# A change to a kernel

A Trainium2 kernel in raw Bass. Each change is traced through the code before it is run; then its result is given, and at the end why.

## The inputs

From the reference program:

~~~python
D_MODEL = 1024
BATCH = 1
SEQ = 256
DEPTH = 2
GROUP_WIDTH = D_MODEL // 4
HEAD_DIM = 64
N_FOX_HEADS = GROUP_WIDTH // HEAD_DIM
N_DIL_HEADS = GROUP_WIDTH // HEAD_DIM
N_DIFF_HEADS = GROUP_WIDTH // HEAD_DIM
DIFF_HALF = HEAD_DIM // 2
S5_CH = 16
S5_GROUPS = GROUP_WIDTH // S5_CH
S5_STATE = 64
BLOCK = 128
DIL_PAIRS = ((128, 1), (512, 4), (2048, 16))
REL_BUCKETS = 32
REL_MAX_EXACT = REL_BUCKETS // 2
REL_MAX_DIST = 2048
N_KEYS = 128
N_EXPERTS = N_KEYS * N_KEYS
PEER_HEADS = 8
PEER_TOPK = 16
PEER_QDIM = 256
PEER_CHUNK = 128
RMS_EPS = 1e-6
SPLIT_SIZES = [GROUP_WIDTH, GROUP_WIDTH, GROUP_WIDTH, N_FOX_HEADS,
               GROUP_WIDTH, GROUP_WIDTH, GROUP_WIDTH,
               GROUP_WIDTH, GROUP_WIDTH, GROUP_WIDTH,
               GROUP_WIDTH]
SPLIT_POINTS = [int(v) for v in np.cumsum(SPLIT_SIZES)[:-1]]
IN_WIDTH = int(sum(SPLIT_SIZES))
kernel_name = "hybrid_fox_dilated_diff_s5_peer"
~~~

The reference program's inputs, by name, type and shape:

~~~text
x: float32 [1, 256, 1024]
w_in: float32 [2, 1024, 2564]
b_forget: float32 [2, 4]
w_out: float32 [2, 1024, 1024]
norm_mix: float32 [2, 1024]
norm_ffn: float32 [2, 1024]
fox_q_norm: float32 [2, 64]
fox_k_norm: float32 [2, 64]
dil_q_norm: float32 [2, 64]
dil_k_norm: float32 [2, 64]
diff_q_norm: float32 [2, 32]
diff_k_norm: float32 [2, 32]
diff_lambda: float32 [2, 4, 32]
diff_out_norm: float32 [2, 64]
rel_bias: float32 [32, 8]
s5_a_re: float32 [2, 16, 64]
s5_a_im: float32 [2, 16, 64]
s5_log_dt: float32 [2, 16]
s5_b_re: float32 [2, 16, 64, 16]
s5_b_im: float32 [2, 16, 64, 16]
s5_c_re: float32 [2, 16, 16, 64]
s5_c_im: float32 [2, 16, 16, 64]
s5_d: float32 [2, 16, 16]
s5_glu_w: float32 [2, 256, 256]
s5_glu_b: float32 [2, 256]
peer_wq: float32 [2, 1024, 2048]
peer_keys: float32 [2, 8, 2, 128, 128]
peer_u: float32 [2, 16384, 1024]
peer_v: float32 [2, 16384, 1024]
~~~

## The kernel

This version passes the check below. Parts that the changes do not touch are left out, as marked.

~~~python
import math
from contextlib import ExitStack
import numpy as np
import concourse.bass as bass
from concourse import mybir
ALU = mybir.AluOpType
ACT = mybir.ActivationFunctionType
AX = mybir.AxisListType.X
F32 = mybir.dt.float32
U32 = mybir.dt.uint32
P = 128
D = 1024
SEQ = 256
NB = SEQ // P
DEPTH = 2
KC = D // P
GW = D // 4
HD = 64
NH = GW // HD
DH = HD // 2
S5_G, S5_C, S5_N = 16, 16, 64
NJ = S5_G * S5_N // P
BUCKETS, MAX_EXACT, MAX_DIST = 32, 16, 2048
NK = 128
NE = NK * NK
PH, TOPK = 8, 16
HP = 2 * PH
SLOTS = PH * TOPK
EPS = 1e-6
NEG = -1.0e30
RING_G = 4
HELD = 2 * RING_G
RING = 10
PASSES = DEPTH * NB
HALVES = SLOTS // RING_G
IN_SPLIT = [GW, GW, GW, NH, GW, GW, GW, GW, GW, GW, GW]
IN_ORDER = [7, 10, 8, 9, 1, 2, 0, 3, 5, 6, 4]
IN_W = sum(IN_SPLIT)
SU, FF = 3 * GW, 4 * GW
ZQ_W = FF + NH
KV_W = IN_W - ZQ_W
KEYS, VALS = 0, 3 * GW
BANK_CUTS = [0, 512, 1024, 1536, 1796, 2308, IN_W]
FIRST_CUTS = (0, 1024, 1796, IN_W)
WIN_SLOTS = 3
WIN_AT = 2560
GROUPS = (2, 2, 0, 1)
KEY_GROUPS = (2, 0, 1)
KEYS_DONE = (5, 8, 11)
OUT_CUTS = (0, 2, 4, 6, KC)
R_FQ, R_FK, R_DQ, R_DK = 0, 64, 128, 192
R_CQ, R_CK = 256, 288
R_CO = 320
R_BF = 384
R_LAM = 388
R_LC = 516
R_SD = 520
R_GB = 776
R_W = 1032
C_ID, C_GAIN = 0, 128
C_REST = C_GAIN + 2 * DEPTH * KC
C_TRI, C_ONE, C_MASK, C_TAU = C_REST, C_REST + 128, C_REST + 256, C_REST + 384
C_HM2, C_HM4, C_IOTA = C_REST + 512, C_REST + 514, C_REST + 518
C_FLIP = C_REST + 534
C_W = C_FLIP + 128
S_AR, S_AI, S_DT = 0, 8, 16
S_BR, S_BI = 24, 24 + NJ * S5_C
S_CR = S_BI + NJ * S5_C
S_CI = S_CR + GW
S_W = S_CI + GW
TWO_PI = 2.0 * math.pi
PI_A = 6.28125
PI_B = 0.0019340515136718750
PI_C = TWO_PI - PI_A - PI_B
ROUND = 12582912.0
def bc(ap, axis, n):
    dims = [list(d) for d in ap.ap]
    dims.insert(axis, [0, n])
    return bass.AP(ap.tensor, ap.offset, dims)
def rep(ap, n):
    return bass.AP(ap.tensor, ap.offset, [list(ap.ap[0]), [0, n]])
class Order:
    def __init__(self, eng, sem):
        self.eng, self.sem, self.n = eng, sem, 0
    def __call__(self, ins):
        ins.then_inc(self.sem, 1)
        self.n += 1
        self.eng.wait_ge(self.sem, self.n)
    def free(self, ins):
        ins.then_inc(self.sem, 1)
        self.n += 1
    def join(self):
        self.eng.wait_ge(self.sem, self.n)
def plan_steps():
    project = [[f"project {k}", f"project {k + 1}"] for k in range(0, KC, 2)]
    start = [["rows 0", "square 0"], ["mean 0", "project 0", "project 1"], ["project 2"], ["project 3", "project 4"],
             ["project 5"], ["row", "project 6", "project 7", "z"]]
    middle = [["s5 in", "lam", "qk sums"],
              ["bu", "qk scale 0"],
              ["keys 0", "turn back 0"],
              ["logits 0", "softmax 0", "turn back 1"],
              ["logits 2", "differ 0", "scan 0"],
              ["weights 0", "keys 1", "softmax 1", "scan 1"],
              ["heads 0", "logits 4", "differ 1", "qk scale 1"],
              ["weights 1", "logits 5", "softmax 2", "turn on 0"],
              ["keys 2", "weights 2", "heads 1", "inverse 2", "turn on 1"],
              ["heads 2", "logits 6", "co sums"],
              ["logits 7", "y 0", "softmax 3", "co scale"],
              ["weights 3", "y 1", "s5 out", "inverse 3"],
              ["heads 3", "gate rows"],
              ["glu", "mixed rows 0"],
              ["out 0", "gated"],
              ["mixed rows 1", "out 1"],
              ["out 2"],
              ["out 3"],
              ["rows 1", "square 1", "gain"],
              ["query 0", "mean 1"]]
    search = [["score 0", "query 1", "best 0"], ["score 1", "query 2", "best 1"], ["score 2", "query 3", "pairs 0"],
              ["score 3", "ids 0"], ["best 2"], ["best 3"]]
    spread = [["pairs 1"], [], ["ids 1"], [], ["pairs 2"], [], [], ["ids 2"], [], [], ["pairs 3"], [], [], ["ids 3"]]
    tail = [["pairs 1"], ["ids 1"], ["pairs 2"], ["ids 2"], ["pairs 3"], ["ids 3"]]
    mix = start + middle + search
    assert len(mix) <= HALVES
    plan = []
    def do(names, n):
        for name in names:
            word = name.rsplit(" ", 1)
            if word[-1].isdigit():
                plan.append((word[0], n, int(word[1])))
            else:
                plan.append((name, n, 0))
    first = [["steps 0", "rows 0", "lines", "square 0", "phases 0", "sines 0", "mean 0", "tables 0"],
             ["columns 0", "columns 1", "columns 2", "columns 3", "z 0"],
             ["columns 4", "s5 in", "qk sums 1", "turned 0", "row", "columns 5", "bu", "qk scale 2", "lam"],
             ["keys 0", "columns 6", "columns 7", "turn back 0", "z 1", "next square"],
             ["logits 0", "softmax 0", "next rows", "turn back 1"],
             ["logits 2", "differ 0", "qk sums 2", "next mean", "scan 0"],
             ["columns 8", "weights 0", "softmax 1", "qk scale 3", "scan 1"],
             ["columns 9", "heads 0", "columns 10", "keys 1", "columns 11", "differ 1", "z 2", "qk sums 3", "turn on 0"],
             ["weights 1", "logits 4", "logits 5", "next columns 0", "next columns 1", "qk scale 1", "softmax 2", "turn on 1"],
             ["keys 2", "next columns 2", "weights 2", "heads 1", "next columns 3", "inverse 2"],
             ["heads 2", "logits 6", "co sums"],
             ["logits 7", "y 0", "next columns 4", "softmax 3", "steps 1", "co scale", "phases 1", "angles 0"],
             ["weights 3", "y 1", "next columns 5", "s5 out", "inverse 3", "angles 1"],
             ["heads 3", "gate rows", "angles 2"],
             ["glu", "angles 3", "mixed rows 0"],
             ["out 0", "gated", "angles 4", "sines 1", "mixed rows 1", "out 1", "out 2", "tables 1", "out 3"],
             ["next columns 6", "rows 1", "next columns 7", "next z", "square 1", "gain", "query 4", "turned 1", "mean 1", "score 4"],
             ["quick 0", "best 4", "pairs 4", "query 5", "score 5", "query 1", "score 1", "ids 4", "query 2", "score 2", "best 5", "pairs 5",
              "query 3", "score 3"]]
    for names in first:
        do(names, 0)
    inner = [["ids 5", "best 1"], ["rows 0", "best 2"], ["best 3"],
             ["project 0", "project 1", "project 2", "pairs 1", "ids 1"],
             ["project 3", "project 4", "project 5", "pairs 2", "ids 2"],
             ["row", "project 6", "project 7", "pairs 3", "ids 3", "z"]]
    for n in range(PASSES):
        if n == 0:
            own = [[name for name in names if name.split()[0] in ("best", "pairs", "ids")] for names in inner]
            mixing = [[name for name in names if name.split()[0] not in ("best", "pairs", "ids")] for names in inner] + middle + search
        else:
            own = tail if n + 1 < PASSES else spread
            mixing = mix if n + 1 < PASSES else []
        assert len(mixing) <= HALVES
        for i in range(HALVES):
            if n == PASSES - 1 and i == 0:
                plan.append(("h out", n, 0))
            plan.append(("dots", n, i))
            plan.append(("weigh", n, i))
            if i == 0 and n:
                plan.append(("gathered", n - 1, 0))
            if i == 0:
                plan.append(("rows of v", n, i))
            if i < len(own):
                do(own[i], n)
            if i < len(mixing):
                do(mixing[i], n + 1)
            if i:
                plan.append(("rows of v", n, i))
    plan.append(("gathered", PASSES - 1, 0))
    return plan
def trunk(nc, x_in, w_in, w_out, row_in, gain_ffn, s5_in, glu_w, peer_wq, keys_t, table_uv,
          rel_bias, const_in, bucket_in, out):
    ctx = ExitStack()
    with ctx:
        def sb(name, shape, dt=F32):
            return ctx.enter_context(nc.sbuf_tensor(name, shape, dt))
        def sem(name):
            return ctx.enter_context(nc.semaphore(name))
        ring = sb("ring", [P, RING, 2 * D])
        W = sb("W", [P, 16384])
        x = sb("x", [P, NB, D])
        h = sb("h", [P, NB, D])
        hT = sb("hT", [P, KC, P])
        zkv = sb("zkv", [P, NB, KV_W])
        bias = sb("bias", [P, 2 * NH, SEQ])
        cst = sb("cst", [P, C_W])
        row = sb("row", [P, R_W])
        s5t = sb("s5t", [P, 3072])
        small = sb("small", [P, 416])
        mags = sb("mags", [P, DEPTH, NJ])
        ids = sb("ids", [P, NB, SLOTS], U32)
        gates = sb("gates", [P, NB, SLOTS])
        dots = sb("dots", [P, HELD])
        acts = sb("acts", [P, HELD])
        weights = sb("weights", [P, HELD])
        diag = sb("diag", [P, HELD, P])
        key_rows = sb("key_rows", [P, HP * NK])
        win = W[:, WIN_AT:WIN_AT + WIN_SLOTS * IN_W].rearrange("p (k n) -> p k n", n=IN_W)
        wout_halves = [W[:, c0:c0 + 4096].rearrange("p (k n) -> p k n", k=KC // 2) for c0 in (8192, 4096)]
        wq_first = W[:, 12288:16384].rearrange("p (k n) -> p k n", k=KC)
        wq_slots = [W[:, 2560 + 4096 * i:6656 + 4096 * i].rearrange("p (k n) -> p k n", k=KC) for i in range(2)]
        ring_u, ring_v = ring[:, :, 0:D], ring[:, :, D:2 * D]
        pool = ring[:, :, :].rearrange("p a d -> p (a d)")
        wq_early = pool[:, 16384:20480].rearrange("p (k n) -> p k n", k=KC)
        def wq_at(n, i):
            if i == 0:
                return wq_first
            return wq_early if n == 0 and i == 1 else wq_slots[i % 2]
        first_at = [t.rearrange("p (k n) -> p k n", k=KC) for t in (
            W[:, 8192:16384], pool[:, 0:KC * (FIRST_CUTS[2] - FIRST_CUTS[1])],
            pool[:, 8192:8192 + KC * (FIRST_CUTS[3] - FIRST_CUTS[2])])]
        T = W[:, 0:8192]
        ident, tri = cst[:, C_ID:C_ID + P], cst[:, C_TRI:C_TRI + P]
        triones = cst[:, C_TRI:C_TRI + 2 * P]
        flip = cst[:, C_FLIP:C_FLIP + P]
        ones, causal = cst[:, C_ONE:C_ONE + P], cst[:, C_MASK:C_MASK + P]
        hm2, hm4 = cst[:, C_HM2:C_HM2 + 2], cst[:, C_HM4:C_HM4 + 4]
        mixed = h
        def zq_of(n):
            return h[:, n % NB, :]
        def by(ap, n):
            return ap.rearrange("p (n k) -> p n k", k=n)
        cosT, sinT = by(s5t[:, 0:1024], P), by(s5t[:, 1024:2048], P)
        bT = by(s5t[:, 2048:2560], P)
        cR, cI = s5t[:, 2560:2816], s5t[:, 2816:3072]
        pbuf = by(T[:, 0:1024], SEQ)
        um = by(T[:, 0:1024], P)
        pT = by(T[:, 1024:2048], P)
        qm = T[:, 2048:3072]
        kT = T[:, 3072:3584].rearrange("p (i k) -> p i k", k=SEQ)
        ybuf, sbuf, gT = T[:, 3584:3840], T[:, 3840:4096], T[:, 1024:1280]
        s5a, s5b, s5c, s5d = [by(T[:, 4096 + 1024 * i:5120 + 1024 * i], P) for i in range(4)]
        sq = T[:, 4096:5632].rearrange("p (a n) -> p a n", a=2)
        sq_first = pool[:, 14336:14848].rearrange("p (a n) -> p a n", a=2)
        gain_f, gain_rows = T[0:1, 1024:2048], T[:, 1024:2048]
        co_sq, skip = T[:, 7168:7424], T[:, 7424:7680]
        v16, i16f, best = by(T[:, 0:256], TOPK), by(T[:, 256:512], TOPK), by(T[:, 512:640], TOPK)
        posf, idf = T[:, 640:768], [T[:, 768:896], T[:, 896:1024]]
        i16, pos = by(T[:, 1024:1280].bitcast(U32), TOPK), by(T[:, 1280:1408].bitcast(U32), TOPK)
        posd = T[:, 1408:1536].bitcast(U32)
        cand = by(T[:, 1536:2048], 2 * P)
        hit = T[:, 2048:2560].rearrange("p (n k a) -> p n k a", k=TOPK, a=TOPK)
        kts, z_f = by(key_rows[:, :], NK), small[:, 412:416]
        qts, sc2 = by(W[:, 10752:11776], P), by(W[:, 11776:12288], NK)
        next_hT = diag
        mix_rstd, ffn_rstd = [small[:, 8 + b:9 + b] for b in range(NB)], [small[:, 408 + b:409 + b] for b in range(NB)]
        def gain_cols(n, i):
            c0 = C_GAIN + (2 * (n // NB) + i) * KC
            return cst[:, c0:c0 + KC]
        ps = ctx.enter_context(nc.psum_tensor("ps", [P, 8, 512], F32))
        lines = nc.dram_tensor("lines", [2 * NH, 512], F32, kind="Internal").ap()
        s5_dram = nc.dram_tensor("s5_dram", [DEPTH - 1, P, 3072], F32, kind="Internal").ap()
        cst_in, x_load, x_load_1, line_in = sem("cst_in"), sem("x_load"), sem("x_load_1"), sem("line_in")
        bias_in, lines_out = sem("bias_in"), sem("lines_out")
        s5_in_done = [sem(f"s5_in_{n}") for n in range(DEPTH)]
        lines_ps, lines_copied = sem("lines_ps"), sem("lines_copied")
        s5_tabled, s5_out, out_stored = sem("s5_tabled"), sem("s5_out"), sem("out_stored")
        pair_in = [sem(f"pair_in{i}") for i in range(RING)]
        dots_done, gelu_done, weights_done, diag_ready, v_used = (
            sem("dots_done"), sem("gelu_done"), sem("weights_done"), sem("diag_ready"), sem("v_used"))
        x_done = sem("x_done")
        dve_step, act_step = sem("dve_step"), sem("act_step")
        win_in = [sem(f"win_in{k}") for k in range(WIN_SLOTS)]
        first_in = [sem(f"first_in{k}") for k in range(KC)]
        wq_in = [sem(f"wq_in{k}") for k in range(2)]
        wq_first_in, wq_early_in, wout_low_load = sem("wq_first_in"), sem("wq_early_in"), sem("wout_low_load")
        row_load, s5_load, glu_load, ffn_load, wout_load, keys_load = (
            sem("row_load"), sem("s5_load"), sem("glu_load"), sem("ffn_load"), sem("wout_load"),
            sem("keys_load"))
        sumsq, mean_inv, rstd, h_ready = sem("sumsq"), sem("mean_inv"), sem("rstd"), sem("h_ready")
        rows_ps, rows_dve, rows_act = sem("rows_ps"), sem("rows_dve"), sem("rows_act")
        next_ps, next_dve, next_act = sem("next_ps"), sem("next_dve"), sem("next_act")
        chunk_used, z_ps, z_dve, z_act = sem("chunk_used"), sem("z_ps"), sem("z_dve"), sem("z_act")
        s5_exp, s5_ang, s5_sin, s5_bx, s5_bt_ps = sem("s5_exp"), sem("s5_ang"), sem("s5_sin"), sem("s5_bx"), sem("s5_bt_ps")
        lam_sum, lam_exp = sem("lam_sum"), sem("lam_exp")
        qk_inv, qk_rstd, qk_ready = sem("qk_inv"), sem("qk_rstd"), sem("qk_ready")
        f_bias, f_ln, f_ready = sem("f_bias"), sem("f_ln"), sem("f_ready")
        keys_ps, keys_ready = sem("keys_ps"), sem("keys_ready")
        logit_ps, logit_max, p_exp, p_ready = sem("logit_ps"), sem("logit_max"), sem("p_exp"), sem("p_ready")
        pT_ps, pT_ready, o_ps, o_used = sem("pT_ps"), sem("pT_ready"), sem("o_ps"), sem("o_used")
        co_inv, co_rstd, co_ready = sem("co_inv"), sem("co_rstd"), sem("co_ready")
        uT_ps, um_ready, bu_ps, bu_used = sem("uT_ps"), sem("um_ready"), sem("bu_ps"), sem("bu_used")
        s5_state, y_ps, y_ready, g_ready = sem("s5_state"), sem("y_ps"), sem("y_ready"), sem("g_ready")
        gT_ps, gT_ready, glu_ps, glu_sum, glu_sig, mixed_ready = (
            sem("gT_ps"), sem("gT_ready"), sem("glu_ps"), sem("glu_sum"), sem("glu_sig"), sem("mixed_ready"))
        gain_ps, mT_ps, mT_dve, mT_act, wo_ps, x_ready = sem("gain_ps"), sem("mT_ps"), sem("mT_dve"), sem("mT_act"), sem("wo_ps"), sem("x_ready")
        head_q_ps, head_qT, head_sc, cst_rest = sem("head_q_ps"), sem("head_qT"), sem("head_sc"), sem("cst_rest")
        quick_ready = sem("quick_ready")
        qT_ps, qT_ready, sc_ps, sc_used = sem("qT_ps"), sem("qT_ready"), sem("sc_ps"), sem("sc_used")
        h_in_ps = sem("h_in_ps")
        best_sub, gate_exp, ids_ready, gates_ready = sem("best_sub"), sem("gate_exp"), sem("ids_ready"), sem("gates_ready")
        K_BANK, Q_BANK = (2, 6, 6), (3, 5, 7)
        def o_at(g):
            return ps[:, 3, 0:256] if g == 1 else ps[:, 7, 256:512]
        plan = plan_steps()
        def walk(steps):
            for name, n, i in plan:
                if name in steps:
                    steps[name](n, i)
        line = pool[0:BUCKETS + 2, 7168:7680]
        line_sb = pool[0:2 * NH, 7680:8192]
        tab = pool[0:BUCKETS + 2, 6656:6656 + 2 * NH]
        s5p = [T[:, 7168:7168 + S_W], pool[:, 15360:15360 + S_W]]
        angs = [by(T[:, 1024:2048], P), by(T[:, 2048:3072], P)]
        turn_counts = [by(T[:, 2048:3072], P), by(pool[:, 14336:15360], P)]
        bsc = [T[:, 6144:7168], pool[:, 10240:11264]]
        tables_at = [s5t[:, :], pool[:, 11264:14336]]
        def glu_at(n):
            c0 = 7168 if n == 0 else 2048
            return (T if n else pool)[:, c0:c0 + 2 * GW].rearrange("p (k n) -> p k n", k=2)
        def heads_of(i):
            return slice(i - 4, i - 3) if i >= 4 else slice(2 * i, 2 * i + 2)
        def searched(n, i):
            return {4: 1, 5: 2, 1: 3, 2: 4, 3: 5}[i] if n == 0 else 4 * n + i + 2
        def z_bank(n, bank):
            return (2, 3, 0, 1, 0, 1)[bank] if n == 0 or n == 1 and bank >= 4 else 2 + bank
        def norms(n, i):
            return {(0, 1): 2, (1, 0): 1}.get((n, i), 2 * n + i)
        def z_count(n, bank):
            return 6 * n + 1 + (bank + 2 * (n == 1)) % 6
        def z_counts(n, group):
            return (3 * n + 3, 4 * n + 4) if group is None else (3 * n + (1, 3, 3)[group], 4 * n + (1, 2, 4)[group])
        QK_HEADS = ((0, 16), (8, 16), (0, 4), (4, 8))
        def qk_count(n, i):
            return n + 3 if i == 0 else i
        block = ctx.enter_context(nc.Block())
        @block.sync
        def _(sp):
            x_rows = x_in.rearrange("(b p) d -> p b d", p=P)
            sp.dma_start(cst[:, 0:C_REST], const_in[:, 0:C_REST]).then_inc(cst_in, 16)
            sp.dma_start(x[:, 0, :], x_rows[:, 0, :]).then_inc(x_load, 16)
            sp.dma_start(line, bucket_in).then_inc(line_in, 16)
            sp.dma_start(tab, rel_bias).then_inc(line_in, 16)
            def load_columns(group, rows, k):
                c0, c1 = FIRST_CUTS[group:group + 2]
                src = w_in[0, :, c0:c1].rearrange("(k p) n -> p k n", p=P)
                sp.dma_start(first_at[group][:, rows, :], src[:, rows, :]).then_inc(first_in[k], 16)
            load_columns(0, slice(0, 2), 0)
            sp.dma_start(cst[:, C_REST:C_W], const_in[:, C_REST:C_W]).then_inc(cst_rest, 16)
            sp.dma_start(s5p[0], s5_in[0]).then_inc(s5_in_done[0], 16)
            for k in range(1, 4):
                load_columns(0, slice(2 * k, 2 * k + 2), k)
            load_columns(1, slice(0, 4), 4)
            sp.dma_start(row[:, :], row_in[0].partition_broadcast(P)).then_inc(row_load, 16)
            load_columns(1, slice(4, 8), 5)
            sp.dma_start(x[:, 1, :], x_rows[:, 1, :]).then_inc(x_load_1, 16)
            for k in range(2):
                load_columns(2, slice(4 * k, 4 * k + 4), 6 + k)
            sp.dma_start(s5p[1], s5_in[1]).then_inc(s5_in_done[1], 16)
            def load_chunk(n, k):
                slot = k % WIN_SLOTS
                w = FIRST_CUTS[2] if n == 1 else IN_W
                sp.dma_start(win[:, slot, 0:w], w_in[n // NB, k * P:(k + 1) * P, 0:w]).then_inc(win_in[slot], 16)
# ... lines 365 to 422 left out
        def _(a):
            step = Order(a, act_step)
            def state_steps(_, n):
                a.wait_ge(s5_in_done[n], 16)
                a.activation(small[:, 16:24], s5p[n][:, S_DT:S_DT + NJ], ACT.Exp).then_inc(s5_exp, 1)
            def phases(_, n):
                a.wait_ge(s5_ang, 2 * n + 1)
                a.activation(mags[:, n, :], small[:, 24:32], ACT.Exp).then_inc(s5_exp, 1)
            def lines_out(n, i):
                a.wait_ge(lines_ps, 1)
                a.activation(line_sb, ps[0:2 * NH, 0, :], ACT.Copy).then_inc(lines_copied, 1)
            def sines(_, n):
                sinT, cosT = by(tables_at[n][:, 1024:2048], P), by(tables_at[n][:, 0:1024], P)
                a.wait_ge(s5_ang, 2 * n + 2)
                a.activation(sinT, angs[n], ACT.Sin).then_inc(s5_sin, 1)
                a.activation(cosT, angs[n], ACT.Sin, scale=0.5).then_inc(s5_sin, 1)
            def turned(_, n):
                if n:
                    a.wait_ge(s5_bt_ps, n + 1)
                    a.activation(tables_at[n][:, 2048:2560], ps[:, 0, :], ACT.Copy).then_inc(s5_tabled, 1)
            def square(n, i):
                m, b = norms(n, i), n % NB
                if i == 0:
# ... lines 446 to 455 left out
                a.activation(T[:, 0:D] if i else h[:, b, :], x[:, b, :], ACT.Square, accum_out=small[:, 0:1]).then_inc(sumsq, 1)
            def mean(n, i):
                a.wait_ge(mean_inv, norms(n, i) + 1)
                a.activation((mix_rstd, ffn_rstd)[i][n % NB], small[:, 4:5], ACT.Sqrt).then_inc(rstd, 1)
            def next_square(n, i):
                square(n + 1, 0)
            def next_mean(n, i):
                mean(n + 1, 0)
            def next_rows(n, i):
                a.wait_ge(next_ps, 1)
                for k in range(4, KC):
                    a.activation(next_hT[:, k, :], ps[:, 1, (k - 4) * P:(k - 3) * P], ACT.Copy,
                                 scale=gain_cols(n, 0)[:, k:k + 1]).then_inc(next_act, 1)
            def next_z(n, i):
                z_out(n + 1, 2)
            def rows(n, i):
                m = 2 * n + i
                a.wait_ge(cst_in, 16)
                a.wait_ge(rows_ps, m + 1)
                for k in range(4, KC):
                    a.activation(hT[:, k, :], ps[:, 3 + 2 * i, (k - 4) * P:(k - 3) * P], ACT.Copy,
                                 scale=gain_cols(n, i)[:, k:k + 1]).then_inc(rows_act, 1)
            def layer_row(n, i):
                if n % NB == 0:
                    a.wait_ge(lam_sum, n // NB + 1)
                    a.activation(small[:, 42:44], small[:, 40:42], ACT.Exp).then_inc(lam_exp, 1)
            def z_out(n, i):
                b = n % NB
                a.wait_ge(rstd, norms(n, 0) + 1)
                kv = zkv[:, b, :].rearrange("p (s k) -> p s k", s=2)
                for bank, dst in ((1, kv[:, :, 512:768]), (2, kv[:, :, 0:256]), (4, kv[:, :, 256:512]), (5, zq_of(n)[:, 256:512])):
                    if n == 0 and bank // 2 != i or n == 1 and (bank >= 4) != (i == 2):
                        continue
                    a.wait_ge(z_ps, z_count(n, bank))
                    src = ps[:, z_bank(n, bank), 0:BANK_CUTS[bank + 1] - BANK_CUTS[bank]]
                    a.activation(dst, src if bank == 5 else by(src, 256), ACT.Copy, scale=mix_rstd[b]).then_inc(z_act, 1)
            def s5_inputs(n, i):
                a.wait_ge(uT_ps, n + 1)
                if n == 0:
                    a.wait_ge(cst_rest, 16)
                else:
                    a.wait_ge(ids_ready, searched(n - 1, 3))
                u2 = T[:, 0:1024].rearrange("p (h j t) -> p h j t", h=2, j=4)
                for j in range(4):
                    a.activation(u2[:, :, j, :], by(ps[:, 2, 0:256], P), ACT.Copy, scale=hm4[:, j:j + 1]).then_inc(um_ready, 1)
            def keys(n, g):
                b = n % NB
                nk = P * (b + 1)
                a.wait_ge(keys_ps, 3 * n + g + 1)
                a.wait_ge(logit_ps, 4 * n + (0, 2, 3)[g])
                tq = by(ps[:, Q_BANK[g], 0:256], P)
                hm, c = (hm2, 2) if g else (hm4, 4)
                q4 = qm[:, 0:256 * c].rearrange("p (i c t) -> p i c t", i=2, c=c)
                for j in range(c):
                    a.activation(q4[:, :, j, :], tq, ACT.Copy, scale=hm[:, j:j + 1]).then_inc(keys_ready, 1)
                a.activation(kT[:, :, 0:nk], ps[:, K_BANK[g], 0:2 * nk].rearrange("p (i k) -> p i k", k=nk), ACT.Copy)\
                    .then_inc(keys_ready, 1)
            def qk_sums(n, i):
                if i in (0, 2):
                    a.wait_ge(f_bias, n + 1)
                    step(a.activation(small[:, 56:60], small[:, 48:52], ACT.Abs))
                    step(a.activation(small[:, 56:60], small[:, 56:60], ACT.Exp, scale=-1.0))
                    a.activation(small[:, 64:68], small[:, 56:60], ACT.Ln, bias=1.0).then_inc(f_ln, 1)
                a.wait_ge(qk_inv, qk_count(n, i))
                h0, h1 = QK_HEADS[i]
                inv, rs = [small[:, c:c + 32].rearrange("p (a n) -> p a n", a=2)[:, :, h0:h1] for c in (96, 128)]
                a.activation(rs, inv, ACT.Sqrt).then_inc(qk_rstd, 1)
            def softmax(n, g):
                nk = P * (n % NB + 1)
                lg = ps[:, 2:4, :].rearrange("p c n -> p (c n)")
                a.wait_ge(logit_max, 4 * n + g + 1)
                if 4 * n + g:
                    a.wait_ge(pT_ps, 4 * n + g)
                    a.wait_ge(p_ready, 4 * n + g)
                for i in range(4):
                    a.activation(pbuf[:, i, 0:nk], lg[:, i * nk:(i + 1) * nk], ACT.Exp, bias=small[:, 72 + i:73 + i],
                                 accum_out=small[:, 80 + i:81 + i]).then_inc(p_exp, 1)
# ... lines 533 to 544 left out
            def co_sums(n, i):
                a.wait_ge(co_inv, n + 1)
                a.activation(small[:, 196:200], small[:, 192:196], ACT.Sqrt).then_inc(co_rstd, 1)
            def s5_output(n, i):
                a.wait_ge(y_ready, n + 1)
                a.activation(ybuf, ybuf, ACT.Gelu_apprx_tanh).then_inc(g_ready, 1)
            def gate_rows(n, i):
                a.wait_ge(gT_ps, n + 1)
                a.wait_ge(o_ps, 4 * n + 4)
                a.activation(gT, ps[:, 6, 0:256], ACT.Copy).then_inc(gT_ready, 1)
            def glu_out(n, i):
                a.wait_ge(glu_sum, n + 1)
                a.activation(sbuf, sbuf, ACT.Sigmoid).then_inc(glu_sig, 1)
            def mixed_rows(n, i):
                a.wait_ge(mT_ps, 2 * n + i + 1)
                k = 4 + 2 * i
                a.activation(hT[:, k:k + 2, :], by(ps[:, 5, i * 256:i * 256 + 256], P), ACT.Copy).then_inc(mT_act, 1)
            def query(n, i):
                if i == 4:
                    a.wait_ge(head_q_ps, 1)
                    a.activation(qts[:, 0:2, :], by(ps[:, 6, 0:256], P), ACT.Copy).then_inc(head_qT, 1)
                    return
                if i == 5:
                    a.wait_ge(qT_ps, 1)
                    a.activation(qts[:, 2:4, :], by(ps[:, 6, 256:512], P), ACT.Copy).then_inc(qT_ready, 1)
                    return
                a.wait_ge(qT_ps, 4 * n + i + 1)
                a.activation(qts[:, 4 * (i % 2):4 * (i % 2) + 4, :], by(ps[:, 6 + i % 2, :], P), ACT.Copy).then_inc(qT_ready, 1)
            def find_ids(n, i):
                heads = heads_of(i)
                part = gates[:, n % NB, TOPK * heads.start:TOPK * heads.stop]
                a.wait_ge(best_sub, searched(n, i))
                a.wait_ge(rstd, norms(n, 1) + 1)
                a.activation(part, part, ACT.Exp, scale=ffn_rstd[n % NB]).then_inc(gate_exp, 1)
            def h_out(n, i):
                a.wait_ge(h_ready, n + 1)
                a.wait_ge(qT_ready, 4 * n + 4)
                a.activation(ps[:, 6:8, :].rearrange("p c n -> p (c n)"), h[:, n % NB, :], ACT.Copy).then_inc(h_in_ps, 1)
            def take_dots(n, i):
                m, g = HALVES * n + i, i % 2
                if i == 0:
                    a.wait_ge(rstd, norms(n, 1) + 1)
                a.wait_ge(dots_done, RING_G * (m + 1))
                if m >= 2:
                    a.wait_ge(weights_done, m - 1)
                a.activation(acts[:, g * RING_G:(g + 1) * RING_G], dots[:, g * RING_G:(g + 1) * RING_G],
                             ACT.Gelu_apprx_tanh, scale=ffn_rstd[n % NB]).then_inc(gelu_done, 1)
            def weigh(n, i):
                m, g = HALVES * n + i, i % 2
                a.wait_ge(weights_done, m + 1)
                if m == 0:
                    a.wait_ge(z_ps, 8)
                if m >= 2:
                    a.wait_ge(v_used, RING_G * (m - 1))
                for s in range(g * RING_G, (g + 1) * RING_G):
                    a.activation(diag[:, s, :], ident, ACT.Copy, scale=weights[:, s:s + 1]).then_inc(diag_ready, 1)
            walk({"steps": state_steps, "phases": phases, "lines": lines_out, "sines": sines, "turned": turned, "square": square, "mean": mean, "rows": rows,
                  "next square": next_square, "next mean": next_mean, "next rows": next_rows, "next z": next_z,
                  "row": layer_row, "z": z_out, "s5 in": s5_inputs, "keys": keys, "qk sums": qk_sums, "softmax": softmax,
                  "weights": head_weights, "co sums": co_sums, "s5 out": s5_output, "gate rows": gate_rows, "glu": glu_out,
                  "mixed rows": mixed_rows, "query": query, "ids": find_ids, "h out": h_out, "dots": take_dots, "weigh": weigh})
        @block.vector
        def _(v):
            step = Order(v, dve_step)
            v.wait_ge(cst_in, 16)
            def reduce_angle(t, k):
                step(v.tensor_scalar(k, t, 1.0 / TWO_PI, ROUND, ALU.mult, ALU.add))
                step(v.tensor_scalar(k, k, ROUND, None, ALU.subtract))
                for part in (PI_A, PI_B, PI_C):
                    step(v.scalar_tensor_tensor(out=t, in0=k, scalar=-part, in1=t, op0=ALU.mult, op1=ALU.add))
            def phases(_, n):
                ar, ai = s5p[n][:, S_AR:S_AR + NJ], s5p[n][:, S_AI:S_AI + NJ]
                th, kk = small[:, 208:216], small[:, 216:224]
# ... lines 618 to 626 left out
            def turn_by(n, i):
                ang, counts = angs[n], turn_counts[n]
                if i == 0:
                    step(v.tensor_tensor(ang, bc(small[:, 208:216], 2, P), bc(cst[:, C_TAU:C_TAU + P], 1, NJ), ALU.mult))
                    step(v.tensor_scalar(counts, ang, 1.0 / TWO_PI, ROUND, ALU.mult, ALU.add))
                    step(v.tensor_scalar(counts, counts, ROUND, None, ALU.subtract))
                elif i < 4:
                    step(v.scalar_tensor_tensor(out=ang, in0=counts, scalar=-(PI_A, PI_B, PI_C)[i - 1], in1=ang,
                                                op0=ALU.mult, op1=ALU.add))
                else:
                    v.tensor_scalar(ang, ang, 3.1415925, -3.1415925, ALU.min, ALU.max).then_inc(s5_ang, 1)
            def angles(_, i):
                turn_by(1, i)
            def tables(_, n):
                ar, ai, mag = s5p[n][:, S_AR:S_AR + NJ], s5p[n][:, S_AI:S_AI + NJ], mags[:, n, :]
                at = tables_at[n]
# ... lines 643 to 678 left out
            def turned(_, n):
                if n == 0:
                    v.wait_ge(s5_bt_ps, 1)
                    v.tensor_copy(tables_at[0][:, 2048:2560], ps[:, 4, :]).then_inc(s5_tabled, 1)
            def mean(n, i):
                m = norms(n, i)
                v.wait_ge(sumsq, m + 1)
                if m:
                    v.wait_ge(rstd, m)
                step(v.tensor_scalar(small[:, 4:5], small[:, 0:1], 1.0 / D, EPS, ALU.mult, ALU.add))
                v.reciprocal(small[:, 4:5], small[:, 4:5]).then_inc(mean_inv, 1)
            def rows(n, i):
                v.wait_ge(rows_ps, 2 * n + i + 1)
                v.tensor_tensor(hT[:, 0:4, :], by(ps[:, 2 + 2 * i, :], P), bc(gain_cols(n, i)[:, 0:4], 2, P), ALU.mult)\
                    .then_inc(rows_dve, 1)
            def next_mean(n, i):
                mean(n + 1, 0)
            def next_rows(n, i):
                v.wait_ge(next_ps, 1)
                v.tensor_tensor(next_hT[:, 0:4, :], by(ps[:, 0, :], P), bc(gain_cols(n, 0)[:, 0:4], 2, P), ALU.mult)\
                    .then_inc(next_dve, 1)
            def gain(n, i):
                b = n % NB
                v.wait_ge(x_ready, n + 1)
                if n:
                    v.wait_ge(gain_ps, n)
                else:
                    v.wait_ge(ffn_load, 16)
                gains = ps[:, 2:4, :].rearrange("p c n -> p (c n)") if n else gain_rows
                v.tensor_tensor(h[:, b, :], x[:, b, :], gains, ALU.mult).then_inc(h_ready, 1)
                v.wait_ge(h_ready, n + 1)
# ... lines 710 to 721 left out
            def lam_out(n, i):
                if n % NB:
                    return
                v.wait_ge(lam_exp, n // NB + 1)
                step(v.tensor_tensor(nlam, small[:, 43:44], small[:, 42:43], ALU.subtract))
                step(v.tensor_tensor(nlam, nlam, row[:, R_LC:R_LC + 1], ALU.subtract))
            nlam = small[:, 44:45]
            def z_out(n, i):
                b = n % NB
                v.wait_ge(rstd, norms(n, 0) + 1)
                for bank, c0, c1, dst in ((0, 0, 512, zq_of(n)[:, 512:1024]), (3, 0, GW, zq_of(n)[:, 0:GW]), (3, GW, GW + NH, z_f)):
                    if n == 0 and bank // 2 != i:
                        continue
                    v.wait_ge(z_ps, z_count(n, bank))
                    v.tensor_scalar(dst, ps[:, z_bank(n, bank), c0:c1], mix_rstd[b], None, ALU.mult).then_inc(z_dve, 1)
# ... lines 737 to 797 left out
            def s5_scan(n, c):
                buf = (s5a, s5b)[c]
                for j in range(NJ):
                    init = 0.0 if n % NB == 0 else carry[:, c * NJ + j:c * NJ + j + 1]
                    step.free(v.tensor_tensor_scan(buf[:, j, :], rep(mags[:, n // NB, j:j + 1], P), buf[:, j, :], init,
                                                   ALU.mult, ALU.add))
                step.join()
# ... lines 805 to 817 left out
            def softmax(n, g):
                nk = P * (n % NB + 1)
                v.wait_ge(logit_ps, 4 * n + g + 1)
                lg = by(ps[:, 2:4, :].rearrange("p c n -> p (c n)")[:, 0:4 * nk], nk)
                step(v.reduce_max(small[:, 76:80], lg, AX))
                v.tensor_scalar(small[:, 72:76], small[:, 76:80], -1.0, None, ALU.mult).then_inc(logit_max, 1)
            def inverse(n, g):
                inv = small[:, 84 + 4 * (g % 2):88 + 4 * (g % 2)]
                v.wait_ge(p_exp, 16 * n + 4 * g + 4)
                v.reciprocal(inv, small[:, 80:84]).then_inc(p_ready, 1)
                v.wait_ge(p_ready, 4 * n + g + 1)
# ... lines 829 to 842 left out
            def heads(n, g):
                b = n % NB
                v.wait_ge(o_ps, 4 * n + g + 1)
                if g >= 2:
                    c0 = (g - 2) * GW
                    v.tensor_tensor(by(mixed[:, b, c0:c0 + GW], HD), by(o_at(g), HD),
                                    bc(small[:, 76 + 4 * g:80 + 4 * g], 2, HD), ALU.mult).then_inc(o_used, 1)
                else:
                    v.tensor_copy(mixed[:, b, 2 * GW + g * P:2 * GW + (g + 1) * P], o_at(g)[:, 0:P]).then_inc(o_used, 1)
            def co_sums(n, i):
                v.wait_ge(o_used, 4 * n + 2)
                co = mixed[:, n % NB, 2 * GW:3 * GW]
                step(v.tensor_tensor(co_sq, co, co, ALU.mult))
                step(v.reduce_sum(small[:, 192:196], by(co_sq, HD), AX))
                step(v.tensor_scalar(small[:, 192:196], small[:, 192:196], 1.0 / HD, EPS, ALU.mult, ALU.add))
                v.reciprocal(small[:, 192:196], small[:, 192:196]).then_inc(co_inv, 1)
            def co_scale(n, i):
                v.wait_ge(co_rstd, n + 1)
                co = by(mixed[:, n % NB, 2 * GW:3 * GW], HD)
                step(v.tensor_tensor(co, co, bc(small[:, 196:200], 2, HD), ALU.mult))
                v.tensor_tensor(co, co, bc(row[:, R_CO:R_CO + HD], 1, NH), ALU.mult).then_inc(co_ready, 1)
            def s5_output(n, i):
                step(v.tensor_tensor(skip, zq_of(n)[:, SU:SU + GW], row[:, R_SD:R_SD + GW], ALU.mult))
                v.wait_ge(y_ps, n + 1)
                v.tensor_tensor(ybuf, skip, ps[:, 6, 0:256], ALU.add).then_inc(y_ready, 1)
            def glu_out(n, i):
                v.wait_ge(glu_ps, n + 1)
                v.tensor_tensor(sbuf, ps[:, 6, 0:256], row[:, R_GB:R_GB + GW], ALU.add).then_inc(glu_sum, 1)
            def gated(n, i):
                v.wait_ge(glu_sig, n + 1)
                v.tensor_tensor(mixed[:, n % NB, 3 * GW:4 * GW], ybuf, sbuf, ALU.mult).then_inc(mixed_ready, 1)
            def mixed_rows(n, i):
                if i == 0:
                    v.wait_ge(mT_ps, 2 * n + 1)
                    v.tensor_copy(hT[:, 0:4, :], by(ps[:, 4, :], P)).then_inc(mT_dve, 1)
            def out_rows(n, i):
                if i == 3:
                    b = n % NB
                    v.wait_ge(wo_ps, n + 1)
                    v.tensor_tensor(x[:, b, :], x[:, b, :], ps[:, 2:4, :].rearrange("p c n -> p (c n)"), ALU.add).then_inc(x_ready, 1)
            def quick(n, i):
                scores = [ps[:, 2, k * NK:(k + 1) * NK] for k in range(2)]
                sums = cand[:, 0, 0:64]
# ... lines 886 to 892 left out
                step(v.tensor_tensor(by(sums, 8), bc(v16[:, 0, 0:8], 2, 8), bc(v16[:, 1, 0:8], 1, 8), ALU.add))
                step(v.max(best[:, 0, 0:8], sums))
                step.free(v.tensor_copy(i16f[:, 0:2, 0:8], i16[:, 0:2, 0:8]))
                step(v.max_index(pos[:, 0, 0:8], best[:, 0, 0:8], sums))
                pos_f = pos.rearrange("p n k -> p (n k)")[:, slots]
                for s in range(2):
# ... lines 899 to 906 left out
                step(v.scalar_tensor_tensor(out=idf[0][:, slots], in0=idf[0][:, slots], scalar=float(NK), in1=idf[1][:, slots],
                                            op0=ALU.mult, op1=ALU.add))
                v.tensor_copy(ids[:, 0, slots], idf[0][:, slots]).then_inc(quick_ready, 1)
                v.wait_ge(quick_ready, 1)
            def best_scores(n, i):
# ... lines 912 to 936 left out
                v.wait_ge(sc_used, searched(n, i))
            def pairs(n, i):
                heads = heads_of(i)
                two = [(k, cand[:, k - heads.start, :]) for k in range(heads.start, heads.stop)]
# ... lines 941 to 943 left out
                for k, c in two:
                    step.free(v.max(best[:, k, 0:8], c))
                step.join()
                for k, c in two:
                    step.free(v.max_index(pos[:, k, 0:8], best[:, k, 0:8], c))
                step.join()
                for k, c in two:
                    step.free(v.match_replace(c, best[:, k, 0:8], c, NEG))
                step.join()
                for k, c in two:
                    step.free(v.max(best[:, k, 8:16], c))
                step.join()
                for k, c in two:
                    step.free(v.max_index(pos[:, k, 8:16], best[:, k, 8:16], c))
                step.join()
            def find_ids(n, i):
# ... lines 960 to 963 left out
                g3 = by(gates[:, b, part], TOPK)
                v.tensor_tensor(g3, best[:, heads, :], bc(best[:, heads, 0], 2, TOPK), ALU.subtract).then_inc(best_sub, 1)
                step(v.tensor_copy(i16f[:, keys, :], i16[:, keys, :]))
                pos_f = pos.rearrange("p n k -> p (n k)")[:, part]
# ... lines 968 to 981 left out
                rest = slice(8, TOPK) if i == 4 else part
                v.tensor_copy(ids[:, b, rest], idf[0][:, rest]).then_inc(ids_ready, 1)
                v.wait_ge(gate_exp, searched(n, i))
                step(v.reduce_sum(small[:, 400:400 + count], g3, AX))
# ... lines 986 to 1002 left out
            def weigh(n, i):
                m, g, b = HALVES * n + i, i % 2, n % NB
                ss = slice(g * RING_G, (g + 1) * RING_G)
                v.wait_ge(gelu_done, m + 1)
                if m >= 2:
                    v.wait_ge(diag_ready, RING_G * (m - 1))
                v.tensor_tensor(weights[:, ss], acts[:, ss], gates[:, b, i * RING_G:(i + 1) * RING_G], ALU.mult)\
                    .then_inc(weights_done, 1)
            def gathered(n, i):
                b = n % NB
                v.wait_ge(v_used, SLOTS * (n + 1))
                v.tensor_tensor(x[:, b, :], x[:, b, :], ps[:, 0:2, :].rearrange("p c n -> p (c n)"), ALU.add).then_inc(x_done, 1)
            walk({"phases": phases, "angles": angles, "tables": tables, "turned": turned, "mean": mean, "rows": rows, "gain": gain,
                  "next mean": next_mean, "next rows": next_rows,
                  "row": layer_row, "lam": lam_out, "z": z_out, "qk sums": qk_sums, "qk scale": qk_scale, "turn back": turn_back,
                  "scan": s5_scan, "turn on": s5_turn_on, "softmax": softmax, "inverse": inverse, "differ": differ,
                  "heads": heads, "co sums": co_sums, "co scale": co_scale, "s5 out": s5_output, "glu": glu_out, "gated": gated,
                  "mixed rows": mixed_rows, "out": out_rows, "quick": quick, "best": best_scores, "pairs": pairs, "ids": find_ids,
                  "dots": take_dots, "weigh": weigh, "gathered": gathered})
        @block.tensor
        def _(pe):
# ... lines 1024 to 1045 left out
            def turned(_, n):
                pe.wait_ge(s5_bx, n + 1)
                if n:
                    pe.wait_ge(z_act, 6)
                for k in range(4):
                    mm = pe.transpose(ps[:, 4 - 4 * n, k * P:(k + 1) * P], bsc[n][:, 512 + k * P:512 + (k + 1) * P], ident)
                mm.then_inc(s5_bt_ps, 1)
            def lines_out(n, i):
                pe.wait_ge(line_in, 32)
                pe.matmul(ps[0:2 * NH, 0, :], tab, line, start=True, stop=True).then_inc(lines_ps, 1)
# ... lines 1056 to 1077 left out
            def next_rows(n, i):
                pe.wait_ge(x_load_1, 16)
                pe.wait_ge(z_dve, 3)
                pe.wait_ge(z_act, 2)
                for k in range(KC):
                    mm = pe.transpose(ps[:, k // 4, (k % 4) * P:(k % 4 + 1) * P], x[:, 1, k * P:(k + 1) * P], ident)
                mm.then_inc(next_ps, 1)
            def next_columns(n, i):
                k = KC - 1 - i
                if i == 0:
                    pe.wait_ge(z_act, 4)
                for bank in (4, 5):
                    c0, c1 = BANK_CUTS[bank:bank + 2]
                    a0 = c0 - FIRST_CUTS[2]
                    mm = pe.matmul(ps[:, bank - 4, 0:c1 - c0], next_hT[:, k, :], first_at[2][:, k, a0:a0 + c1 - c0],
                                   start=(i == 0), stop=(i == KC - 1))
                    if i == KC - 1:
                        mm.then_inc(z_ps, 1)
            def project(n, k):
                if k == 0:
                    pe.wait_ge(rows_dve, 2 * n + 1)
# ... lines 1099 to 1110 left out
            def s5_inputs(n, i):
                pe.wait_ge(z_act, 4 * n + 4 if n else 1)
                pe.wait_ge(z_dve, 3 * n + 3 if n else 1)
                for j in range(2):
                    mm = pe.transpose(ps[:, 2, j * P:(j + 1) * P], zq_of(n)[:, SU + j * P:SU + (j + 1) * P], ident)
                mm.then_inc(uT_ps, 1)
# ... lines 1117 to 1146 left out
            def logits(n, j):
# ... lines 1148 to 1163 left out
                for i in part:
                    dst = lg[:, i * nk:(i + 1) * nk]
                    own = lg[:, i * nk + b * P:(i + 1) * nk]
                    if g < 2:
                        q, k = qm[:, g * 512 + i * P:g * 512 + (i + 1) * P], kT[:, g, 0:nk]
# ... lines 1169 to 1171 left out
                    if g == 2:
                        for s in range(b + 1):
                            ls = small[:, 352 + s * NH + i:353 + s * NH + i]
                            nls = small[:, 360 + s * NH + i:361 + s * NH + i]
                            pe.matmul(dst, tri if s == b else ones, rep(ls, nk), start=False, stop=False)
                            pe.matmul(own if s == b else dst, rep(nls, P), tri if s == b else triones, start=False, stop=False)
                        mm = pe.matmul(own, ident, causal, start=False, stop=True)
                    else:
                        t = i if g == 3 else NH + 2 * g + i // 2
# ... lines 1181 to 1218 left out
            def s5_y(n, i):
                if i == 0:
                    pe.wait_ge(s5_state, n + 1)
                    pe.wait_ge(keys_ready, KEYS_DONE[2] * n + KEYS_DONE[2])
                for j in range(4 * i, 4 * i + 4):
                    y = ps[:, 6, j * 32:(j + 1) * 32]
                    pe.matmul(y, s5c[:, j, :], cR[:, 32 * j:32 * (j + 1)], start=True, stop=False)
                    mm = pe.matmul(y, s5b[:, j, :], cI[:, 32 * j:32 * (j + 1)], start=False, stop=True)
                if i:
                    mm.then_inc(y_ps, 1)
            def gate_rows(n, i):
                pe.wait_ge(g_ready, n + 1)
                for j in range(2):
                    mm = pe.transpose(ps[:, 6, j * P:(j + 1) * P], ybuf[:, j * P:(j + 1) * P], ident)
                mm.then_inc(gT_ps, 1)
            def glu_out(n, i):
                pe.wait_ge(gT_ready, n + 1)
                pe.wait_ge(glu_load, 16 * (n + 1))
                for j in range(2):
                    mm = pe.matmul(ps[:, 6, 0:256], gT[:, j * P:(j + 1) * P], glu_at(n)[:, j, :], start=(j == 0), stop=(j == 1))
                mm.then_inc(glu_ps, 1)
            def mixed_rows(n, i):
                if i == 0:
                    pe.wait_ge(o_used, 4 * n + 4)
                    pe.wait_ge(co_ready, n + 1)
                    pe.wait_ge(pT_ready, 4 * n + 4)
                else:
                    pe.wait_ge(mixed_ready, n + 1)
                    pe.wait_ge(mT_act, 2 * n + 1)
                for k in range(6 * i, 6 + 2 * i):
                    mm = pe.transpose(ps[:, 4 + k // 4, (k % 4) * P:(k % 4 + 1) * P], mixed[:, n % NB, k * P:(k + 1) * P], ident)
                mm.then_inc(mT_ps, 1)
            def out_rows(n, i):
# ... lines 1252 to 1262 left out
                if i == 3:
                    mm.then_inc(wo_ps, 1)
            def query(n, q):
                part, q = (range(4), q) if q < 4 else (range(2 * q - 8, 2 * q - 6), 0)
                if q == 0:
# ... lines 1268 to 1283 left out
                mm.then_inc(qT_ps if part[-1] == 3 else head_q_ps, 1)
            def score(n, q):
                part, q = (range(4), q) if q < 4 else (range(2 * q - 8, 2 * q - 6), 0)
                if q == 0:
# ... lines 1288 to 1298 left out
            def add_rows(n, i):
# ... lines 1300 to 1306 left out
                for j in range(RING_G):
# ... lines 1308 to 1313 left out
                    mm.then_inc(v_used, 1)
            walk({"lines": lines_out, "turned": turned, "rows": rows, "project": project,
                  "columns": first_columns, "next rows": next_rows, "next columns": next_columns, "s5 in": s5_inputs, "bu": bu, "keys": keys,
                  "logits": logits, "weights": head_weights, "heads": heads, "y": s5_y, "gate rows": gate_rows, "glu": glu_out,
                  "mixed rows": mixed_rows, "out": out_rows, "query": query, "score": score, "rows of v": add_rows})
        @block.gpsimd
        def _(gp):
            gp.wait_ge(lines_copied, 1)
            gp.dma_start(lines, line_sb).then_inc(lines_out, 16)
            gp.wait_ge(lines_out, 16)
            for i in (4, 5, 6, 7, 0, 1, 2, 3):
                windows = bass.AP(lines.tensor, i * 512, [[1, P], [1, SEQ]])
                gp.dma_start(bias[:, i, :], windows).then_inc(bias_in, 16)
            for n in range(PASSES):
                b = n % NB
                for i in range(HALVES):
# ... lines 1330 to 1338 left out
                    for k in range(RING_G * i, RING_G * (i + 1)):
# ... lines 1340 to 1349 left out
                        gp.indirect_dma_start(ring[:, t % RING, :], None, table_uv,
                                              bass.IndirectOffsetOnAxis(ap=ids[:, b, k:k + 1], axis=0)).then_inc(pair_in[t % RING], 16)
def shape_constants(norm_mix, norm_ffn):
    c = np.zeros((P, C_W), np.float32)
# ... lines 1354 to 1382 left out
def mask_rows():
    c = np.zeros((2, 2 * NH), np.float32)
    c[0, :NH] = c[1, NH:] = 1.0
    return c
def layer_constants():
    c = np.zeros((DEPTH, 4), np.float32)
    for n in range(DEPTH):
        lam = 0.8 - 0.6 * math.exp(-0.3 * n)
        c[n] = lam, 1.0 - lam, n * NE, 0.0
    return c
def kernel(x, w_in, b_forget, w_out, norm_mix, norm_ffn, fox_q_norm, fox_k_norm, dil_q_norm, dil_k_norm,
# ... lines 1394 to 1397 left out
    L = DEPTH
    rows = np.concatenate([np.asarray(t).reshape(L, -1) for t in (
        fox_q_norm, fox_k_norm, dil_q_norm, dil_k_norm, diff_q_norm, diff_k_norm, diff_out_norm, b_forget,
        diff_lambda, layer_constants(), s5_d, s5_glu_b)], axis=1)
    def by_state(t):
        t = np.asarray(t)
        t = t.reshape((L, NJ, 2, S5_N) + t.shape[3:])
        t = np.moveaxis(t, 1, 3)
        return t.reshape((L, P, -1))
    def c_blocks(t):
        t = np.asarray(t)
        o = np.zeros((L, 2, S5_N, NJ, 2, S5_C), t.dtype)
        for g in range(2):
            o[:, g, :, :, g, :] = t.reshape(L, NJ, 2, S5_C, S5_N)[:, :, g].transpose(0, 3, 1, 2)
        return o.reshape(L, P, GW)
    parts = np.split(np.asarray(w_in), np.cumsum(IN_SPLIT)[:-1], axis=2)
    w_in = np.concatenate([parts[i] for i in IN_ORDER], axis=2)
    dt = np.repeat(np.asarray(s5_log_dt)[:, :, None], S5_N, axis=2)
# ... lines 1416 to 1426 left out
    args = {k: nc.dram_tensor(k, v.shape, mybir.dt.from_np(v.dtype), kind="ExternalInput").ap() for k, v in arrays.items()}
    out = nc.dram_tensor("out", (SEQ, D), F32, kind="ExternalOutput").ap()
# ... lines 1429 to 1432 left out
~~~

## The check

Each version is built for the chip and then run in the instruction-level simulator with its race detector on. The run must end, and the outputs must be finite and agree with the reference within bounds. A version can fail by a data race, a semaphore race, a deadlock, NaN or inf, wrong values, a read of memory that it has not written, or a refusal by the build. The simulator fills memory that was never written with NaN and refuses most reads of bytes that still belong to an earlier tile. The race detector takes semaphore waits and drains, with what follows from them, as order. Queue order serves between TensorE's matmuls and transposes, except in the row-tile case below; on another engine it does not order a compute instruction's write after an earlier compute instruction's read, whatever the distance. It also counts as data races, when nothing orders them, two engines on one PSUM bank and 32-partition quadrant, reads included; two matmuls from different row tiles of one tiling mode into one bank and quadrant; and two Pool instructions in which different Q7 cores both read or both write the same 16 partitions, the cores being counted from each operand's start partition. A wait on an engine's compute instruction covers its earlier compute instructions. Most reads of SBUF or PSUM bytes last written under another tensor's name are refused, padding included.

## Change 1, to the kernel above

~~~diff
--- before.py
+++ after.py
@@ -129,7 +129,7 @@
                 plan.append((word[0], n, int(word[1])))
             else:
                 plan.append((name, n, 0))
-    first = [["steps 0", "rows 0", "lines", "square 0", "phases 0", "sines 0", "mean 0", "tables 0"],
+    first = [["rows 0", "steps 0", "lines", "square 0", "phases 0", "sines 0", "mean 0", "tables 0"],
              ["columns 0", "columns 1", "columns 2", "columns 3", "z 0"],
              ["columns 4", "s5 in", "qk sums 1", "turned 0", "row", "columns 5", "bu", "qk scale 2", "lam"],
              ["keys 0", "columns 6", "columns 7", "turn back 0", "z 1", "next square"],
@@ -146,11 +146,10 @@
              ["glu", "angles 3", "mixed rows 0"],
              ["out 0", "gated", "angles 4", "sines 1", "mixed rows 1", "out 1", "out 2", "tables 1", "out 3"],
              ["next columns 6", "rows 1", "next columns 7", "next z", "square 1", "gain", "query 4", "turned 1", "mean 1", "score 4"],
-             ["quick 0", "best 4", "pairs 4", "query 5", "score 5", "query 1", "score 1", "ids 4", "query 2", "score 2", "best 5", "pairs 5",
-              "query 3", "score 3"]]
+             ["quick 0", "best 4", "pairs 4", "query 5", "score 5", "query 1", "score 1", "ids 4", "best 5", "pairs 5"]]
     for names in first:
         do(names, 0)
-    inner = [["ids 5", "best 1"], ["rows 0", "best 2"], ["best 3"],
+    inner = [["ids 5", "query 2", "score 2", "best 1"], ["query 3", "score 3", "best 2"], ["rows 0", "best 3"],
              ["project 0", "project 1", "project 2", "pairs 1", "ids 1"],
              ["project 3", "project 4", "project 5", "pairs 2", "ids 2"],
              ["row", "project 6", "project 7", "pairs 3", "ids 3", "z"]]
~~~

### Trace

1. The diff, hunk by hunk.
 - Hunk 1: in `first[0]`, "steps 0" and "rows 0" swap. Touched: `small[:, 16:24]`, `s5_exp`, `hT[:, 4:8]`, bank 3, `rows_act`.
 - Hunk 2: "query 2", "score 2", "query 3", "score 3" leave the last list of `first`. Touched: `qts`, banks 4 to 7, `qT_ps`, `qT_ready`, `sc_ps`.
 - Hunk 3: the same names enter `inner[0]` and `inner[1]`. "rows 0" moves from `inner[1]` to `inner[2]`, beside "best 3".

2. Hunk 1. "steps" is a key only in the scalar walk, so the vector and tensor streams keep their order. ScalarE now runs `a.wait_ge(cst_in, 16)`, `a.wait_ge(rows_ps, m + 1)` with m = 0, and its four copies before `a.wait_ge(s5_in_done[n], 16)`. Can this close a cycle? `rows_ps` comes from TensorE, whose stream has no "steps" entry; its rows body is left out. The only thing newly delayed is the Exp. Before the swap, the rows copies followed that Exp, so no earlier ScalarE work is taken away from TensorE; only a TensorE rows wait on `s5_exp` would hurt, and no printed line has one. The two bodies write disjoint bytes: `small[:, 16:24]` against `hT`. No fault visible here.

3. Hunk 2, counts. In the old `first` the pass-0 queries were "query 4" (`head_q_ps`), then "query 5", "query 1", "query 2", "query 3", each raising `qT_ps` through `mm.then_inc(qT_ps if part[-1] == 3 else head_q_ps, 1)`. That makes 4 for pass 0 and agrees with `a.wait_ge(qT_ps, 4 * n + i + 1)`: query (0,1) waits for 2, (0,2) for 3, (0,3) for 4. After the change `first` leaves `qT_ps` at 2.

4. Hunk 3, with which pass number are the moved names emitted? For n = 0 the lists are split: `own` keeps names starting with "best", "pairs" or "ids"; everything else goes to `mixing`. Then `do(own[i], n)` uses n = 0, while `do(mixing[i], n + 1)` uses n = 1. So "query 2" and "score 2" become ("query", 1, 2) and ("score", 1, 2). At i = 1 the same holds for 3. No ("query", 0, 2) or ("query", 0, 3) exists any more. Pass 1 gets queries 2 and 3 twice: here, and again from `search`.
 The list length is unchanged: 6 + 20 + 6 = 32, so `assert len(mixing) <= HALVES` holds (128 / 4 = 32) and the plan is built.

5. ScalarE trip i = 0 of pass 0: dots, weigh, then ids (0,5), then query (1,2). That body takes `a.wait_ge(qT_ps, 4 * n + i + 1)` = 4 + 2 + 1 = 7. `qT_ps` stands at 2 after `first`.

6. Can TensorE raise it to 7 meanwhile? Its stream has query (1,2) at i = 0 and (1,3) at i = 1, which if reached bring 3 and 4. The next increments are queries (1,0), (1,1), (1,2) from `middle` and `search`; the third brings 7. Before them stands "s5 in" of pass 1, with `pe.wait_ge(z_act, 4 * n + 4 if n else 1)`, that is 8.

7. `z_act` by then: z (0,0) and z (0,1) give banks 1, 2, 4, 5, thus 4; "next z" for pass 1 gives banks 4 and 5, thus 6. The two for banks 1 and 2 come from "z" in `inner[5]`, which ScalarE reaches only after its query (1,2). So TensorE stops at 6 < 8 while ScalarE stops at `qT_ps` at most 4 < 7. The cycle is closed by printed lines. The hidden waits in TensorE query, project and add_rows can only stop it sooner.

8. best (0,2) on VectorE now lacks a pass-0 score behind it; its wait is left out, and the ids of heads 4 and 5 would need that score. VectorE also needs `gelu_done` from ScalarE for weigh (0,1), and dots (0,1) on ScalarE lies after the stuck query.
 Could a race come earlier? TensorE query (1,2) and score (1,2) may write banks and `sc_ps` early, but their waits are left out. With pass-1 counts they would more likely block than run. It remains a possibility only.
 "rows 0" one trip later, as rows (1,0), lies behind the stuck query on ScalarE.

9. Weighing. The swap in hunk 1 shows no fault. The moved queries take pass number 1 through `do(mixing[i], n + 1)`, so ScalarE waits for `qT_ps` 7 while TensorE needs `z_act` 8 from behind that wait. This holds on every schedule; an early race over unseen lines is only possible. The forecast is a deadlock in the first trips of pass 0.

Verdict before the run: it deadlocks (chance of passing: 2 in 100).

### Result

The version deadlocked.

~~~text
DeadlockException: Deadlock detected!
simulate(): machine quiescent with 25 timeline(s) still parked — deadlock:
  core 0 I-2540: parked on SemWait { wait: SyncWait { sync_type: semaphore, id: 124, ant_name: Some("gelu_done"), wait_mode: sem_ge_imm, wait_value: Some(2), wait_reg: None }, receive_overhead_ns: 7 }
  core 0 I-363: parked on SemWait { wait: SyncWait { sync_type: semaphore, id: 218, ant_name: Some("qT_ps"), wait_mode: sem_ge_imm, wait_value: Some(7), wait_reg: None }, receive_overhead_ns: 8 }
[cut]
~~~

## Trying a fix

Steps 4 to 7 hold: `qT_ps` 7 is ScalarE's query (1,2), and `gelu_done` 2 is VectorE's weigh (0,1) behind it; the list is cut. The moved query and score names must be emitted with pass 0, so both filters of `inner` must count them as own.

~~~diff
--- before.py
+++ after.py
@@ -156,6 +156,6 @@
     for n in range(PASSES):
         if n == 0:
-            own = [[name for name in names if name.split()[0] in ("best", "pairs", "ids")] for names in inner]
-            mixing = [[name for name in names if name.split()[0] not in ("best", "pairs", "ids")] for names in inner] + middle + search
+            own = [[name for name in names if name.split()[0] in ("query", "score", "best", "pairs", "ids")] for names in inner]
+            mixing = [[name for name in names if name.split()[0] not in ("query", "score", "best", "pairs", "ids")] for names in inner] + middle + search
         else:
             own = tail if n + 1 < PASSES else spread
~~~

Queries (0,2) and (0,3) now wait for `qT_ps` 3 and 4, raised in trips 0 and 1. The filters touch only `inner`, so pass 1 keeps its queries from `middle` and `search`. "rows 0" still follows query (0,3), the last reader of the old `hT`. The new risk is a left-out wait: TensorE now runs rows of v (0,0) before query (0,2), which would deadlock if the first gathers wait for all four `qT_ps` counts. The printed order favours a pass. Chance of passing: 76 in 100.

The patched version passed the check.

The run confirms that pass number 0 suffices with the change's order of `inner` kept; the patched version was not run on a chip. The patch cures the fault and gives up nothing of the change; hunk 1 was not run alone. "Steps 4 to 7 hold" is false of step 7: z (0, 2) gives banks 4 and 5. The forecast's risk over the gathers was a guess at left-out waits. The pass bears out no deadlock there.

## Why change 1 failed

The deciding rule comes from the code: a semaphore wait never ends when increments that it needs can come only after it. In the kernel before the change the moved query and score names stood in `first`, emitted by `do(names, 0)`, so no filter could give them another pass number. The cycle is in the program's own waits, so a chip would hang too (not run).

The trace in hindsight. Steps 4 and 5 decided it: `do(mixing[i], n + 1)` and the wait for 7 against 2.

Step 7 is false in two places. "z (0,0) and z (0,1) give banks 1, 2, 4, 5": they give banks 1 and 2, and z (0, 2) gives 4 and 5; the total of 4 stands. "TensorE stops at 6 < 8": it stops no later than project (1, 0), where `rows_dve` is 2 and `pe.wait_ge(rows_dve, 2 * n + 1)` needs 3. The third "rows" of VectorE stands at i = 2, behind its park at i = 1, so "s5 in" is never reached. Step 9 repeats the wrong stop: TensorE does not stand at `z_act` 8, although the deadlock that it forecasts is right.

Step 8's early race rested on left-out waits; the failing run reports only the deadlock. Its missing pass-0 scores are restored in the patched version, where both filters keep "query" and "score" in `own`.

To carry over. When step names move between lists of a generated plan, follow each name through the filter to the pass number it is emitted with, then put that number into its wait and count the increments that can precede it on every engine.
